# A change to a kernel

A Trainium2 kernel in Tile for eight cores. Each change is traced through the code before it is run; then its result is given, and at the end why.

## The inputs

From the reference program:

~~~python
D_MODEL = 1024
BATCH = 1
SEQ = 512
DEPTH = 2
N_A = DEPTH // 2
N_B = DEPTH - N_A
POOL_WINDOWS = (2, 4, 8, 16)
POOL_GROUPS = len(POOL_WINDOWS)
GC = D_MODEL // POOL_GROUPS
N_HEADS = 16
HEAD_DIM = D_MODEL // N_HEADS
D_FF = 4 * D_MODEL
Q_BLOCK = 128
EPS = 1e-6
kernel_name = "yoco_pool_stickbreak_trunk"
_drawn_inputs = setup_float32
def setup_float32(seed: int = 0) -> dict:
    key = jax.random.key(0)
    ks = jax.random.split(key, 16)
    D, HD = D_MODEL, N_HEADS * HEAD_DIM
    nrm = lambda k, shape, fan_in: jax.random.normal(k, shape, jnp.float32) * (fan_in ** -0.5)
    gain = lambda k, shape: 1.0 + 0.05 * jax.random.normal(k, shape, jnp.float32)
    return {
        "x": jax.random.normal(ks[0], (BATCH, SEQ, D), jnp.float32),
        "pool_w": nrm(ks[1], (N_A, POOL_GROUPS, GC, GC), GC),
        "pool_scale": 0.5 + jax.random.uniform(ks[2], (N_A, D), jnp.float32),
        "w_q": nrm(ks[3], (N_B, D, HD), D),
        "w_kv": nrm(ks[4], (D, 2 * HD), D),
        "kv_norm_g": gain(ks[5], (D,)),
        "w_o": nrm(ks[6], (N_B, HD, D), HD),
        "w_up": nrm(ks[7], (DEPTH, D, D_FF), D),
        "w_down": nrm(ks[8], (DEPTH, D_FF, D), D_FF),
        "mix_pre_g": gain(ks[9], (DEPTH, D)),
        "mix_post_g": gain(ks[10], (DEPTH, D)),
        "mlp_pre_g": gain(ks[11], (DEPTH, D)),
        "mlp_post_g": gain(ks[12], (DEPTH, D)),
    }
def setup_float32(seed=0):
    import zlib
    import numpy as np
    out = dict(_drawn_inputs(seed))
    spreads = {}
    factors = {}
    for name, (base, spread) in spreads.items():
        noise = np.random.default_rng([zlib.crc32(name.encode()), seed]).standard_normal(out[name].shape)
        drawn = base * np.exp(spread * noise) if base else spread * noise
        out[name] = __import__('jax').numpy.asarray(drawn.astype(out[name].dtype))
    for name, factor in factors.items():
        out[name] = (out[name] * factor).astype(out[name].dtype)
    return out
def setup_inputs():
    return {k: jnp.asarray(v).astype(jnp.bfloat16) for k, v in setup_float32(0).items()}
~~~

## The kernel

This version passes the check below.

~~~python
import ml_dtypes
import numpy as np
import concourse.bass as bass
from concourse import mybir
from concourse.expressions_rust import smax
BF = mybir.dt.bfloat16
F32 = mybir.dt.float32
ACTF = mybir.ActivationFunctionType
ALU = mybir.AluOpType
AX = ("core_a", "core_b", "hbm")
D, S, TC, NC = 1024, 512, 16, 4
EPS = 1e-6
NEG = -1e30
WINDOWS = (2, 4, 8, 16)
def input_shard_spec():
    return {
        "w_q": (None, None, AX),
        "w_o": (None, AX, None),
        "w_up": (None, None, AX),
        "w_down": (None, AX, None),
    }
def _band_table():
    tab = np.zeros((8, 128, 5, 64), np.float32)
    for r in range(8):
        for c in range(NC):
            start = max(16 * r - 16, 0) if c == 0 else 128 * c + 16 * r - 16
            for i in range(TC):
                t = 128 * c + 16 * r + i
                col = c * 16 + i
                for g, w in enumerate(WINDOWS):
                    n = min(t + 1, w)
                    for s in range(t - n + 1, t + 1):
                        tab[r, c * 32 + s - start, g, col] += 1.0 / n
                    tab[r, c * 32 + t - start, g, col] -= 1.0
                tab[r, c * 32 + t - start, 4, col] = 1.0
    return tab.reshape(8, 128, 320).astype(ml_dtypes.bfloat16)
def _const_table():
    c = np.zeros((128, 5, 128), np.float32)
    k = np.arange(128)[:, None]
    m = np.arange(128)[None, :]
    c[:, 0] = k == m
    c[:, 1] = 1.0
    c[:, 2] = -1.0 * (k > m)
    c[:, 3] = -1.0
    c[:, 4] = np.where(k < m, 0.0, NEG)
    return c.reshape(128, 640).astype(ml_dtypes.bfloat16)
class Buf:
    def __init__(self, pool, shape, dtype, name, bufs=None):
        self.pool, self.shape, self.dtype, self.name, self.bufs = pool, shape, dtype, name, bufs
        self.tile, self.acc, self.users = None, [], []
        self.psum = name in ("mm", "z", "r", "o", "sm")
    @property
    def t(self):
        if self.tile is None:
            self.tile = self.pool.tile(self.shape, self.dtype, name=self.name, tag=self.name, bufs=self.bufs)
        return self.tile
class Op:
    def __init__(self, alts, g, rel, late, bias, lat):
        self.alts, self.g, self.rel, self.late, self.bias = alts, g, rel, late, bias
        self.lat = LAT[alts[0][0]] if lat is None else lat
        self.deps, self.bufs, self.succ = set(), [], []
        self.start = self.end = self.ins = None
LAT = {"PE": 0.2, "ACT": 0.14, "DVE": 0.14, "POOL": 0.15, "DMA": 0.3}
PRIO_TABLE = {
    'attn': {0: 262.12, 1: 245.47, 2: 163.06, 3: 108.19},
    'b1': {0: 319.92, 1: 330.75, 2: 396.75, 3: -208.66},
    'b1n': {0: 42.22, 1: 262.99, 2: 481.58, 3: 194.81},
    'b2': {0: 511.55, 1: 93.47, 2: 189.86, 3: 155.47},
    'dn0': {0: 127.38, 1: 77.16, 2: 36.48, 3: -79.14},
    'dn1': {0: -204.91, 1: -118.32, 2: -140.28, 3: 391.07},
    'dn2': {0: 172.22, 1: -88.77, 2: 79.67, 3: 3.08},
    'fin': {0: -85.89, 1: -183.91, 2: -23.16, 3: 226.93},
    'foldkv_norm_g0128': {0: -328.04},
    'foldmix_pre_g1128': {0: -55.11},
    'foldmlp_pre_g0512': {0: -50.18},
    'foldmlp_pre_g1512': {0: -112.38},
    'load': {0: -429.31, 1: -135.58},
    'n0': {0: -32.47, 1: -49.03, 2: -410.31, 3: -650.87},
    'pre': {0: -148.61, 1: -73.36, 2: -144.77, 3: -226.64},
    'qkv': {0: -185.91, 1: -86.66, 2: -215.15, 3: 137.90},
    'up0': {0: -111.20, 1: 297.41, 2: 63.38, 3: 63.99},
    'up1': {0: 137.01, 1: 618.85, 2: 67.84, 3: 59.15},
}
PRIO = {(st, c): v for st, row in PRIO_TABLE.items() for c, v in row.items()}
JOINT = ((("fin", 0), ("fin", 1)),)
class Sched:
    def __init__(self):
        self.ops, self.c, self.stage = [], 0, "n0"
    def at(self, stage, c):
        self.stage, self.c = stage, c
    def op(self, alts, r=(), w=(), rel=0.0, late=0.0, bias=0.0, lat=None):
        o = Op(alts, (self.stage, self.c), rel, late, bias, lat)
        for wr, lst in ((False, r), (True, w)):
            for k in lst:
                b, sub = k if isinstance(k, tuple) else (k, None)
                for s2, o2, w2 in b.acc:
                    both_pe = alts[0][0] == o2.alts[0][0] == "PE"
                    if o2 is not o and ((wr or w2) and (sub is None or s2 is None or sub == s2) or (b.psum and not both_pe)):
                        o.deps.add(o2)
                b.acc.append((sub, o, wr))
                if b not in o.bufs:
                    o.bufs.append(b)
                    b.users.append(o)
        self.ops.append(o)
        return o
    def prepare(self):
        for i, o in enumerate(self.ops):
            o.i = i
            for d in o.deps:
                d.succ.append(o)
            o.ring = [b for b in o.bufs if b.bufs]
        for o in reversed(self.ops):
            o.cp = min(a[1] for a in o.alts) + max((o.lat + s.late + s.cp for s in o.succ), default=0.0)
    def run(self, prio):
        for o in self.ops:
            o.end, o.left, o.t0 = None, len(o.deps), o.rel
            o.p = o.cp + o.bias + prio.get(o.g, 4.0 * (NC - 1 - o.g[1]) + (8.0 if o.g == ("n0", 0) else 0.0))
            for b in o.ring:
                b.live = False
        free = {e: 0.0 for e in LAT}
        rings = {}
        order = []
        ready = [o for o in self.ops if o.left == 0]
        while ready:
            best = None
            for o in ready:
                t0, ok = o.t0, True
                for b in o.ring:
                    if not b.live:
                        ring = rings.setdefault((id(b.pool), b.name), [])
                        if len(ring) >= b.bufs:
                            for u in ring[-b.bufs].users:
                                if u.end is None:
                                    ok = False
                                    break
                                if u.end + u.lat > t0:
                                    t0 = u.end + u.lat
                            if not ok:
                                break
                if not ok:
                    continue
                for eng, dur, fn in o.alts:
                    st = max(t0, free[eng])
                    key = (int(st * 10), -o.p, st + dur, o.i)
                    if best is None or key < best[0]:
                        best = (key, o, eng, st, dur, fn)
            assert best is not None, "no op can run"
            _, o, eng, st, dur, fn = best
            o.eng, o.start, o.end, o.fn = eng, st, st + dur, fn
            free[eng] = o.end
            for b in o.ring:
                if not b.live:
                    b.live = True
                    rings.setdefault((id(b.pool), b.name), []).append(b)
            ready.remove(o)
            order.append(o)
            for s in o.succ:
                s.left -= 1
                same = eng == "PE" and s.alts[0][0] == "PE"
                s.t0 = max(s.t0, o.end + (0.0 if same else o.lat) + s.late)
                if s.left == 0:
                    ready.append(s)
        assert len(order) == len(self.ops)
        order.sort(key=lambda o: o.start)
        self.makespan = max(o.end for o in order)
        return order
def _group_table():
    t = np.arange(64) // 4
    return (t[:, None] == t[None, :]).astype(np.float32)
def kernel(tc, ins, outs):
    nc = tc.nc
    PE, DVE, ACT, POOL, SP = nc.tensor, nc.vector, nc.scalar, nc.gpsimd, nc.sync
    out = outs[0]
    band_d = nc.inline_tensor(_band_table(), name="bandtab")
    const_d = nc.inline_tensor(_const_table(), name="consttab")
    group_d = nc.inline_tensor(_group_table(), name="grouptab")
    with (
        tc.sbuf_pool(name="const", bufs=1) as cp,
        tc.sbuf_pool(name="work", bufs=2) as wp,
        tc.psum_pool(name="pmm", bufs=3) as pmm,
        tc.psum_pool(name="pz", bufs=2) as pz,
        tc.psum_pool(name="pr", bufs=1) as pr,
        tc.psum_pool(name="po", bufs=1) as po,
        tc.psum_pool(name="psm", bufs=1) as psm,
    ):
        S = Sched()
        op = S.op
        def const(shape, dtype, name):
            return Buf(cp, shape, dtype, name)
        def work(shape, dtype, name, bufs=4):
            return Buf(wp, shape, dtype, name, 1 if name.endswith("48") else bufs)
        def pe(n, cols, fn, **k):
            return op([("PE", n * max(0.027, cols * 0.000515), fn)], **k)
        def act(n, fn, psum=False, **k):
            return op([("ACT", (0.05 if psum else 0.09) + n / 1200, fn)], **k)
        def dve(n, fn, rate=1, **k):
            return op([("DVE", 0.07 + n / 960 / rate, fn)], **k)
        def copy(n, out_, in_, **k):
            return op([
                ("ACT", 0.05 + n / 1200, lambda: ACT.copy(out_(), in_())),
                ("DVE", 0.07 + n / 960, lambda: DVE.tensor_copy(out_(), in_())),
            ], **k)
        pid = SP.partition_id()
        xh = const([128, D], BF, "xh")
        tab = const([128, 5, 64], BF, "tab")
        rb = const([128, 5, 64], BF, "rb")
        cst = const([128, 5, 128], BF, "cst")
        graw = const([80, 128], BF, "graw")
        poolw = const([128, 4, 2, 256], BF, "poolw")
        x2d = ins["x"][0]
        SP.dma_start(out=xh.t[32:96, :], in_=x2d[bass.ds(pid * 16 + 112, 256), :].rearrange("(c r) d -> c r d", r=128)[:, 0:32, :])
        SP.dma_start(out=xh.t[96:128, :], in_=x2d[bass.ds(pid * 16 + 368, 32), :])
        SP.dma_start(out=xh.t[0:32, :], in_=x2d[bass.ds(smax(pid * 16 - 16, 0), 32), :])
        SP.dma_start(out=tab.t[:], in_=band_d[bass.ds(pid, 1), :, :].rearrange("o k (g t) -> (o k) g t", g=5))
        row = 0
        gidx = {}
        POOL.dma_start(out=cst.t[:, 0:1, :], in_=const_d[:, 0:128].rearrange("p (a b) -> p a b", a=1))
        for i, (nm, n) in enumerate((("mix_pre_g", 2), ("pool_scale", 1), ("mix_post_g", 2), ("mlp_pre_g", 2), ("mlp_post_g", 2), ("kv_norm_g", 1))):
            src = ins[nm][:, :] if nm != "kv_norm_g" else ins[nm][:].unsqueeze(0)
            (ACT if i in (0, 1, 5) else POOL).dma_start(out=graw.t[row:row + 8 * n, :], in_=src.rearrange("l (k p) -> (l k) p", p=128))
            for l in range(n):
                gidx[nm, l] = row // 8 + l
            row += 8 * n
        ACT.preload_act_table_set("natural_log_exp_and_others")
        for g in range(4):
            SP.dma_start(out=poolw.t[:, g, :, :], in_=ins["pool_w"][0, g].rearrange("(k p) d -> p k d", p=128))
        for b, tm in ((xh, 4.55), (tab, 5.0), (graw, 5.3)):
            op([("DMA", 0.0, None)], w=[b], rel=tm - 0.3)
        op([("DMA", 0.0, None)], w=[(cst, 0)], rel=4.0)
        for g in range(4):
            op([("DMA", 0.0, None)], w=[(poolw, 2 * g), (poolw, 2 * g + 1)], rel=5.25 + 0.4 * g)
        wup = [const([128, 8, 512], BF, f"wup{l}") for l in range(2)]
        wdn = [const([128, 4, 1024], BF, f"wdn{l}") for l in range(2)]
        wq = const([128, 8, 128], BF, "wq")
        wk = const([128, 8, 128], BF, "wk")
        wv = const([128, 8, 128], BF, "wv")
        wo = const([128, 1024], BF, "wo")
        grp = const([64, 64], F32, "grp")
        gtok = const([64, 256], BF, "gtok")
        last_pe = []
        def gated(mk, t, early):
            def go():
                on = None
                if not early:
                    for o in last_pe:
                        if o.end <= S.now - 1.3:
                            on = o
                    x = S.exch
                    if x is not None:
                        src = max((d for d in x.deps if d.ins is not None), key=lambda d: d.end, default=None)
                        if src is not None and (on is None or src.end > on.end):
                            on = src
                d = mk()
                if on is not None:
                    tc.add_manual_dep(d.ins, on.ins.ins.name, mybir.DependencyInfo(mybir.DependencyClass.Sync, mybir.DependencyReason.DATA), reason="weights follow exchanges")
            return go
        def load(b, sub, mk, t, dur, early=False):
            op([("DMA", dur, gated(mk, t, early))], w=[b] if sub is None else [(b, k) for k in sub], rel=t, bias=0.0 if early else -10.0, lat=0.9)
        def up_src(l, i):
            return ins["w_up"][l].rearrange("(k p) f -> p k f", p=128)[:, 2 * i:2 * i + 2, :]
        def dn_src(l, i):
            return ins["w_down"][l].rearrange("(k p) f -> p k f", p=128)[:, i:i + 1, :]
        kvv = ins["w_kv"][:, :].rearrange("(k p) f -> p k f", p=128)
        def ld_up(l, t, early=False):
            for i in range(4):
                load(wup[l], (2 * i, 2 * i + 1), lambda i=i: SP.dma_start(out=wup[l].t[:, 2 * i:2 * i + 2, :], in_=up_src(l, i)), t, 0.79, early)
        def ld_dn(l, t, early=()):
            for i in range(4):
                load(wdn[l], (i,), lambda i=i: SP.dma_start(out=wdn[l].t[:, i:i + 1, :], in_=dn_src(l, i)), t if i in early or not early else 11.0, 0.79, i in early)
        ident, ntri, nones, mneg = (cst.t[:, i, :] for i in (0, 2, 3, 4))
        ones = cp.tile([128, 128], BF, name="ones")[:]
        zeros = cp.tile([128, 128], BF, name="zeros")[:]
        epst = cp.tile([128, 1], F32, name="epst")
        kz = [const([128, 2, 128], BF, f"kz{c}") for c in range(NC)]
        vz = [const([128, 384], BF, f"vz{c}") for c in range(NC)]
        qs = [const([128, 128], BF, f"qs{c}") for c in range(NC)]
        DVE.memset(zeros, 0.0)
        DVE.memset(epst[:], EPS)
        DVE.memset(ones, 1.0)
        ocol = cp.tile([128, 1], BF, name="ocol")[:]
        DVE.memset(ocol, 1.0 / 128)
        for c in range(NC):
            DVE.memset(kz[c].t[:], 0.0)
            DVE.memset(vz[c].t[:], 0.0)
        def hall(n):
            return [const([128, 8, 8, TC], BF, f"{n}{c}") for c in range(NC)]
        ag_dst = [hall(f"agd{s}_") for s in range(3)]
        rs_src = [hall(f"rss{s}_") for s in range(2)]
        rs_src.append(rs_src[0])
        rs_dst = [hall(f"rsd{s}_") for s in range(3)]
        rg = [const([128, 8, TC], BF, f"rg{c}") for c in range(NC)]
        fin = [const([64, 8, 256], BF, f"fin{c}") for c in range(NC)]
        fo = [const([64, 256], BF, f"fo{c}") for c in range(NC)]
        xt = [const([64, 256], BF, f"xt{c}") for c in range(NC)]
        shared = [b.t[:] for grp in (*ag_dst, *rs_dst) for b in grp] + [b.t[:] for b in fin + rg]
        gT = const([128, 10, 8], F32, "gT")
        def gcol(nm, l, dt):
            return gT.t[:, gidx[nm, l], dt:dt + 1]
        def gain(nm, l, n):
            return gT.t[:, gidx[nm, l], :].unsqueeze(2).broadcast_to([128, 8, n])
        joint, outs_ = {}, []
        def exchange(dst, sub, dst_ap, src, src_ap, kb, srcs=None, **pat):
            key = next((k for k in JOINT if (S.stage, S.c) in k), None)
            if key:
                joint.setdefault(key, [0, None, 0, []])[0] += 1
            def go():
                j = joint[key] if key else [1, None, 0, []]
                if j[1] is None:
                    j[1] = next(S.sems)
                j[2] += S.cc.remote_dma_broadcast_einops(dst_ap(), src_ap(), remote_sem=j[1], **pat)
                j[3].append(dst_ap())
                if len(j[3]) == j[0]:
                    S.cc.wait_inc(j[1], j[2], acquire=j[3])
            e = op([("DMA", kb / 351.0, go)], r=srcs or ([src] if sub is None else [(src, sub)]), w=[(dst, sub)], late=0.5)
            e.is_exch = True
        def fold8(sq, n):
            part = work([128, n], BF, f"part{n}", 2)
            def red():
                with nc.allow_low_precision("partial sums of squares"):
                    return DVE.tensor_reduce(part.t[:], sq.t[:].rearrange("p d t -> p t d"), mybir.AxisListType.X, ALU.add)
            dve(8 * n, red, r=[sq], w=[part])
            return part
        def sumsq(sq, n, lhs=None, E=None, pre=True):
            part = fold8(sq, n) if pre else None
            sps = Buf(psm, [128, n], F32, "sm", 1)
            def go():
                if E is not None:
                    PE.matmul(sps.t[:], lhsT=ones, rhs=E[0].t[:, E[1]], start=True, stop=False)
                if pre:
                    return PE.matmul(sps.t[:], lhsT=ones, rhs=part.t[:], start=E is None, stop=True)
                for dt in range(8):
                    m = PE.matmul(sps.t[:], lhsT=ones if lhs is None else lhs.t[:, dt, :], rhs=sq.t[:, dt, :], start=dt == 0 and E is None, stop=dt == 7)
                return m
            pe((1 if pre else 8) + (E is not None), n, go, r=[part if pre else sq] + ([lhs] if lhs else []) + ([E[0]] if E else []), w=[sps])
            return sps
        def rsq(src, n, direct=False, dt=F32):
            ln, r = work([128, n], F32, f"ln{n}"), work([128, n], dt, f"rr{n}" if dt == F32 else "rb")
            if direct:
                act(n, lambda: ACT.activation(ln.t[:], src.t[:], ACTF.Ln, scale=1.0 / D), r=[src], w=[ln])
            else:
                act(n, lambda: ACT.activation(ln.t[:], src.t[:], ACTF.Ln, bias=epst[:], scale=1.0 / D), r=[src], w=[ln])
            act(n, lambda: ACT.activation(r.t[:], ln.t[:], ACTF.Exp, scale=-0.5), r=[ln], w=[r])
            return r
        def bc(r, n):
            return r.t[:].unsqueeze(1).broadcast_to([128, 8, n])
        def square(m, mk, n, **k):
            sq = work([128, 8, n], BF, f"sq{n}")
            act(8 * n, lambda: ACT.activation(sq.t[:], m(), ACTF.Square), True, r=[mk], w=[sq], **k)
            return sq
        def post(m, mk, g, gk, n, E=None, lhs=None, rel=0.0):
            q, t = work([128, 8, n], F32, f"q{n}"), work([128, 8, n], F32, f"t{n}")
            sq = square(m, mk, n, rel=rel)
            dve(8 * n, lambda: DVE.tensor_tensor(q.t[:], m(), g(), ALU.mult), r=[mk, gk], w=[q], rel=rel + 1.1)
            r = rsq(sumsq(sq, n, lhs, E, lhs is None), n, E is not None)
            for k, c in enumerate(cuts(n)):
                dve(8 * (c.stop - c.start), lambda c=c: DVE.tensor_tensor(t.t[:, :, c], q.t[:, :, c], bc(r, n)[:, :, c], ALU.mult), r=[q, r], w=[(t, k)], bias=-3.0 * k)
            return t
        def cuts(n):
            return [slice(0, 16), slice(16, n)] if n > 16 else [slice(0, n)]
        def epsterm(h, n, k=1):
            sq, v, E = work([128, 8, n], BF, f"sqe{n}"), work([128, n], F32, f"ve{n}"), work([128, k * n], BF, f"E{k}_{n}", 4)
            act(8 * n, lambda: ACT.activation(sq.t[:], h.t[:], ACTF.Square), r=[h], w=[sq])
            sps = sumsq(sq, n)
            dve(n, lambda: DVE.tensor_scalar(v.t[:], sps.t[:], 1.0 / D, EPS, ALU.mult, ALU.add), r=[sps], w=[v])
            vb = (lambda: v.t[:].unsqueeze(2).broadcast_to([128, n, k]))
            dve(k * n, lambda: DVE.scalar_tensor_tensor(E.t[:].rearrange("p (n k) -> p n k", k=k), vb(), EPS * D / 128, vb(), ALU.mult, ALU.mult), r=[v], w=[E])
            return E
        def addres(xb, xs, t, n, send):
            h, x1 = work([128, 8, n], BF, f"h{n}"), work([128, 8, n], F32, f"x1_{n}", 9 if n == TC else 1)
            for k, c in enumerate(cuts(n)):
                dve(8 * (c.stop - c.start), lambda c=c: DVE.tensor_tensor(h.t[:, :, c], xb.t[:, :, xs][:, :, c], t.t[:, :, c], ALU.add), r=[xb, (t, k)], w=[(h, k)], bias=-3.0 * k)
            send(h)
            dve(8 * n, lambda: DVE.tensor_tensor(x1.t[:], xb.t[:, :, xs], t.t[:], ALU.add), r=[xb, t], w=[x1])
            return x1, epsterm(h, n)
        X = [None] * NC
        E = [None] * NC
        full = slice(0, TC)
        def up(l, c, nb):
            S.at(f"up{l}", c)
            hb = ag_dst[2 * l][c]
            u, ur = work([128, 4, 128], BF, "u"), work([128, 4, 128], BF, "ur")
            per = 4 // nb
            for b in range(nb):
                ps = Buf(pmm, [128, per, 128], F32, "mm", 3)
                halves = [(0, range(4)), (1, range(4, 8))] if l == 1 or c == 0 else [(None, range(8))]
                for half, kts in halves:
                    for i in range(per):
                        def go(m=per * b + i, i=i, ps=ps, kts=kts):
                            for kt in kts:
                                mm = PE.matmul(ps.t[:, i, :], lhsT=wup[l].t[:, kt, m * 128:m * 128 + 128], rhs=hb.t[:, :, kt, :], start=kt == 0 and (i == 0 or len(kts) == 8), stop=kt == 7, skip_group_check=len(kts) < 8)
                            return mm
                        pe(len(kts), 128, go, r=[(hb, half)] + [(wup[l], k) for k in kts], w=[(ps, i)])
                sl = slice(per * b, per * b + per)
                act(128 * per, lambda sl=sl, ps=ps: ACT.activation(ur.t[:, sl, :], ps.t[:], ACTF.Relu), True, r=[ps], w=[(ur, b)])
                dve(128 * per, lambda sl=sl: DVE.tensor_tensor(u.t[:, sl, :], ur.t[:, sl, :], ur.t[:, sl, :], ALU.mult), 2, r=[(ur, b)], w=[(u, k) for k in range(per * b, per * b + per)])
            return u
        def down(st, c, wb, w, ub, u, nk, sizes=(4, 4), groups=None):
            S.at(f"dn{st}", c)
            src, dst = rs_src[st][c], rs_dst[st][c]
            groups = groups or [list(range(nk))]
            slot = (lambda k: 2 * (k % 4) + k // 4) if st == 2 else (lambda k: k)
            def view(base, n):
                if st < 2:
                    return src.t[:, :, base:base + n, :].rearrange("p s d t -> p d s t")
                tj = src.t[:].rearrange("p s d t -> p s (d t)").rearrange("p s (i t j) -> p s i t j", i=2, j=4)
                return tj[:, :, base // 4, :, base % 4:base % 4 + n].rearrange("p s t d -> p d s t")
            banks, base = [], 0
            for n in sizes:
                banks.append((base, n, Buf(pmm, [128, n, 128], F32, "mm", 3)))
                base += n
            for gi, kts in enumerate(groups):
                for base, n, ps in banks:
                    step = 2 if nk > 1 else 4
                    for h in range(0, n, step):
                        def go(base=base, ps=ps, h=h, kts=kts, step=step, n=n):
                            for m in range(h, min(h + step, n)):
                                for kt in kts:
                                    first = (m == 0 and kt == 0) if len(groups) > 1 else kt == 0
                                    mm = PE.matmul(ps.t[:, m, :], lhsT=w(kt, slot(base + m) * 128), rhs=u(kt), start=first, stop=kt == nk - 1, skip_group_check=len(groups) > 1)
                            return mm
                        pe(min(step, n - h) * len(kts), 128, go, r=[(ub, k) for k in kts] + [wb], w=[(ps, h)])
            for bi, (base, n, ps) in enumerate(banks):
                copy(128 * n,
                     lambda base=base, n=n: view(base, n),
                     lambda ps=ps: ps.t[:].rearrange("p d (s t) -> p d s t", s=8),
                     r=[ps], w=[(src, base)])
                if base + n in (4, 8):
                    dp = (base + n) // 4 - 1
                    sl = slice(4 * dp, 4 * dp + 4)
                    exchange(dst, dp, lambda sl=sl: dst.t[:, :, sl, :], src, lambda sl=sl: src.t[:, :, sl, :], 128, srcs=[(src, b) for b, _, _ in banks if b // 4 == dp], rearrange="R p S d t -> S p R d t")
        def mlp(l, c):
            last = l == 1 and c == NC - 1
            u = up(l, c, 2 if last else 1)
            down(2 * l, c, wdn[l], lambda kt, o: wdn[l].t[:, kt, o:o + 128], u, lambda kt: u.t[:, kt, :], 4,
                 sizes=(4, 2, 2) if last else (4, 4), groups=[[0, 1], [2, 3]] if last else None)
        def tree(st, c, i, levels):
            src, n = rs_dst[st][c], 8
            sl = slice(4 * i, 4 * i + 4)
            for _ in range(levels):
                n //= 2
                if (st, c, n) not in trees:
                    trees[st, c, n] = work([128, n, 8, TC], BF, f"pa{n}", 2)
                dst = trees[st, c, n]
                dve(64 * n, lambda src=src, dst=dst, n=n: DVE.tensor_tensor(dst.t[:, :, sl, :], src.t[:, 0:n, sl, :], src.t[:, n:2 * n, sl, :], ALU.add), 2, r=[(src, i)], w=[(dst, i)])
                src = dst
            return src, n
        trees = {}
        def reduce(st, c):
            red = work([128, 8, TC], F32, "red", 2)
            for i in range(2):
                sl = slice(4 * i, 4 * i + 4)
                src, n = tree(st, c, i, 2)
                dve(64, lambda sl=sl, src=src: DVE.tensor_tensor(red.t[:, sl, :], src.t[:, 0, sl, :], src.t[:, 1, sl, :], ALU.add), r=[(src, i)], w=[(red, i)])
            return red
        def b1(c):
            S.at("b1", c)
            red = reduce(0, c)
            xb, xs = X[c]
            t = post(lambda: red.t[:], red, lambda: gain("mlp_post_g", 0, TC), gT, TC, E[c])
            h, x1 = work([128, 8, TC], BF, f"h{TC}"), work([128, 8, TC], F32, f"x1_{TC}", 9)
            dve(128, lambda: DVE.tensor_tensor(h.t[:], xb.t[:, :, xs], t.t[:], ALU.add), r=[xb, t], w=[h])
            gather(ag_dst[1][c], h, True)
            dve(128, lambda: DVE.tensor_tensor(x1.t[:], xb.t[:, :, xs], t.t[:], ALU.add), r=[xb, t], w=[x1])
            X[c] = (x1, full)
            S.at("b1n", c)
            sq = work([128, 8, TC], BF, f"sqe{TC}")
            act(128, lambda: ACT.activation(sq.t[:], x1.t[:], ACTF.Square), r=[x1], w=[sq])
            r = rsq(sumsq(sq, TC), TC, dt=BF)
            exchange(rg[c], None, lambda: rg[c].t[:], r, lambda: r.t[:], 32, repeat="R p t -> S p R t")
        def gather(dst, h, kr=False):
            for k in range(2):
                ks = slice(4 * k, 4 * k + 4)
                exchange(dst, k, lambda ks=ks: dst.t[:, ks, :, :] if kr else dst.t[:, :, ks, :], h, lambda ks=ks: h.t[:, ks, :], 128, srcs=[h], repeat="R p k t -> S p k R t" if kr else "R p k t -> S p R k t")
        def b2(c):
            S.at("b2", c)
            red = reduce(1, c)
            t = post(lambda: red.t[:], red, lambda: gain("mix_post_g", 1, TC), gT, TC)
            xb, xs = X[c]
            h, xp = work([128, 8, TC], BF, f"h{TC}"), work([128, 2, TC, 4], BF, "xp")
            dve(128, lambda: DVE.tensor_tensor(h.t[:], xb.t[:, :, xs], t.t[:], ALU.add), r=[xb, t], w=[h])
            gather(ag_dst[2][c], h)
            S.at("pre", c)
            perm = (lambda a: a.rearrange("p (j i) t -> p i t j", i=2))
            dve(128, lambda: DVE.tensor_tensor(xp.t[:], perm(xb.t[:, :, xs]), perm(t.t[:]), ALU.add), r=[xb, t], w=[xp])
            E[c] = epsterm(h, TC, 4)
            tp = Buf(pmm, [64, 2, 128], BF, "mm", 3)
            def go():
                for i in range(2):
                    mm = PE.transpose(tp.t[:, i, :], xp.t[:, i, :, :].rearrange("p t j -> p (t j)"), ident)
                return mm
            pe(3.6, 128, go, r=[xp, (cst, 0)], w=[tp])
            copy(256, lambda: xt[c].t[:], lambda: tp.t[:].rearrange("p i f -> p (i f)"), r=[tp], w=[xt[c]])
        def qkv(c):
            S.at("qkv", c)
            hb = ag_dst[1][c]
            ps, pv, rv = Buf(pmm, [128, 2, 128], F32, "mm", 3), Buf(pmm, [128, 128], F32, "mm", 3), Buf(psm, [128, 1], F32, "sm", 1)
            rc = work([128, 1], F32, "rc")
            for half in range(2):
                kts = range(4 * half, 4 * half + 4)
                for i, w in enumerate((wk, wq)):
                    def go(i=i, w=w, kts=kts):
                        for kt in kts:
                            mm = PE.matmul(ps.t[:, i, :], lhsT=w.t[:, kt, :], rhs=hb.t[:, kt, :, :], start=kt == 0 and i == 0, stop=kt == 7, skip_group_check=True)
                        return mm
                    pe(4, 128, go, r=[(hb, half)] + [(w, k) for k in kts], w=[(ps, i)])
                def gv(kts=kts):
                    for kt in kts:
                        mm = PE.matmul(pv.t[:], lhsT=hb.t[:, kt, :, :], rhs=wv.t[:, kt, :], start=kt == 0, stop=kt == 7)
                    return mm
                pe(4, 128, gv, r=[(hb, half)] + [(wv, k) for k in kts], w=[pv])
            rr = rg[c].t[:].rearrange("p r t -> p (r t)")
            pe(6, 1, lambda: PE.matmul(rv.t[:], lhsT=rr, rhs=ocol, start=True, stop=True), r=[rg[c]], w=[rv])
            dve(1, lambda: DVE.tensor_copy(rc.t[:], rv.t[:]), r=[rv], w=[rc])
            def ekq():
                DVE.tensor_tensor(kz[c].t[0:64, 0, :], ps.t[0:64, 0, :], rr[0:64], ALU.mult)
                DVE.tensor_tensor(kz[c].t[64:128, 1, :], ps.t[64:128, 0, :], rr[64:128], ALU.mult)
                return DVE.scalar_tensor_tensor(qs[c].t[:], ps.t[:, 1, :], 0.125, rr, ALU.mult, ALU.mult)
            op([("DVE", 0.6, ekq)], r=[ps, rg[c]], w=[kz[c], qs[c]])
            vo = (lambda: vz[c].t[:].rearrange("p (h x) -> p h x", x=192)[:, :, 0:64])
            vi = (lambda: pv.t[:].rearrange("p (h x) -> p h x", x=64))
            op([("DVE", 0.2, lambda: DVE.tensor_scalar(vo(), vi(), rc.t[:], None, ALU.mult)),
                ("ACT", 0.17, lambda: ACT.activation(vo(), vi(), ACTF.Copy, scale=rc.t[:]))], r=[pv, rc], w=[vz[c]])
        def attn(c):
            S.at("attn", c)
            sps = {}
            ob = Buf(po, [128, 128], F32, "o", 1)
            for top in range(c, -1, -2):
                js = [j for j in (top, top - 1) if j >= 0]
                nb = len(js)
                w = 256 * nb
                zt = Buf(pz, [128, 2, 2, 128], F32, "z", 2)
                tz, e, sp, a = work([128, 2, 2, 128], F32, "tz", 3), work([128, 2, 2, 128], F32, "e", 3), work([128, 2, 2, 128], BF, "sp", 6), work([128, 2, 2, 128], BF, "a", 3)
                def gz(js=js, zt=zt):
                    first = True
                    for b, j in enumerate(js):
                        for h in range(2):
                            mm = PE.matmul(zt.t[:, b, h, :], lhsT=kz[j].t[:, h, :], rhs=qs[c].t[:], start=first, stop=False, skip_group_check=True)
                            first = False
                        if j == c:
                            mm = PE.matmul(zt.t[:, b, :, :], lhsT=ident, rhs=mneg.unsqueeze(1).broadcast_to([128, 2, 128]), start=False, stop=False, skip_group_check=True)
                    return mm
                pe(1, w + (256 if top == c else 0), gz, r=[kz[j] for j in js] + [qs[c], cst], w=[zt])
                dve(w, lambda zt=zt, tz=tz, nb=nb: DVE.tensor_scalar(tz.t[:, 0:nb], zt.t[:, 0:nb], 30.0, None, ALU.min), r=[zt], w=[tz])
                act(w, lambda tz=tz, e=e, nb=nb: ACT.activation(e.t[:, 0:nb], tz.t[:, 0:nb], ACTF.Exp), r=[tz], w=[e])
                act(w, lambda e=e, nb=nb: ACT.activation(e.t[:, 0:nb], e.t[:, 0:nb], ACTF.Ln, bias=1.0), w=[e])
                dve(w, lambda zt=zt, e=e, sp=sp, nb=nb: DVE.tensor_tensor(sp.t[:, 0:nb], zt.t[:, 0:nb], e.t[:, 0:nb], ALU.max), r=[zt, e], w=[sp])
                dve(w, lambda zt=zt, e=e, tz=tz, nb=nb: DVE.tensor_tensor(zt.t[:, 0:nb], tz.t[:, 0:nb], e.t[:, 0:nb], ALU.subtract), r=[e, tz], w=[zt])
                for b, j in enumerate(js):
                    sps[j] = (sp, b)
                def gt(js=js, zt=zt, nb=nb):
                    for b, j in enumerate(js):
                        for jj in range(c, j, -1):
                            s, sb = sps[jj]
                            PE.matmul(zt.t[:, b, :, :], lhsT=nones, rhs=s.t[:, sb, :, :], start=False, stop=False, skip_group_check=True)
                        s, sb = sps[j]
                        mm = PE.matmul(zt.t[:, b, :, :], lhsT=ntri, rhs=s.t[:, sb, :, :], start=False, stop=b == nb - 1, skip_group_check=True)
                    return mm
                nmm = sum(c - j + 1 for j in js)
                pe(nmm, 256, gt, r=[sps[jj][0] for jj in range(js[-1], c + 1)] + [cst], w=[zt])
                act(w, lambda zt=zt, a=a, nb=nb: ACT.activation(a.t[:, 0:nb], zt.t[:, 0:nb], ACTF.Exp), True, r=[zt], w=[a])
                def ga(js=js, a=a):
                    for b, j in enumerate(js):
                        for h in range(2):
                            mm = PE.matmul(ob.t[:], lhsT=vz[j].t[:, 128 * h:128 * h + 128], rhs=a.t[:, b, h, :], start=j == c and h == 0, stop=j == 0 and h == 1, skip_group_check=True)
                    return mm
                pe(2 * nb, 128, ga, r=[a] + [vz[j] for j in js], w=[ob])
            o = work([128, 128], BF, "ob")
            copy(128, lambda: o.t[:], lambda: ob.t[:], r=[ob], w=[o])
            down(1, c, wo, lambda kt, f: wo.t[:, f:f + 128], o, lambda kt: o.t[:], 1)
        def final(c):
            S.at("fin", c)
            tail = c == NC - 1
            red = Buf(pmm, [64, 2, 128], F32, "mm", 3)
            for i in range(2):
                sb, nr = tree(2, c, i, 0 if tail else 3)
                def go(i=i, sb=sb, nr=nr):
                    for R in range(nr):
                        mm = PE.matmul(red.t[:, i, :], lhsT=sb.t[:, R, 4 * i:4 * i + 4, :].rearrange("p j t -> p (j t)"), rhs=ident, start=R == 0, stop=R == nr - 1)
                    return mm
                pe(nr + 1.6, 128, go, r=[(sb, i), (cst, 0)], w=[(red, i)])
            sqj, ss, q = work([64, 2, 128], BF, "sqj", 2), work([64, 1], F32, "ssj", 2), work([64, 2, 128], F32, "qj", 2)
            act(300, lambda: ACT.activation(sqj.t[:], red.t[:], ACTF.Square, accum_out=ss.t[:]), True, r=[red], w=[sqj, ss])
            dve(256, lambda: DVE.tensor_tensor(q.t[:], red.t[:], gtok.t[:].rearrange("p (i f) -> p i f", i=2), ALU.mult), r=[red, gtok], w=[q])
            sps = Buf(psm, [64, 1], F32, "sm", 1)
            eb = E[c]
            def gs():
                PE.matmul(sps.t[:], lhsT=eb.t[:], rhs=ones[:, 0:1], start=True, stop=False)
                return PE.matmul(sps.t[:], lhsT=grp.t[:], rhs=ss.t[:], start=False, stop=True)
            pe(10, 1, gs, r=[ss, grp, eb], w=[sps])
            ln, r = work([64, 1], F32, "lnt"), work([64, 1], F32, "rrt")
            act(1, lambda: ACT.activation(ln.t[:], sps.t[:], ACTF.Ln, scale=1.0 / D), r=[sps], w=[ln])
            act(1, lambda: ACT.activation(r.t[:], ln.t[:], ACTF.Exp, scale=-0.5), r=[ln], w=[r])
            dve(256, lambda: DVE.scalar_tensor_tensor(fo[c].t[:], q.t[:].rearrange("p i f -> p (i f)"), r.t[:], xt[c].t[:], ALU.mult, ALU.add), r=[q, r, xt[c]], w=[fo[c]])
            n = 2 if tail else 1
            for k in range(n):
                ps_, ts = slice(64 // n * k, 64 // n * (k + 1)), slice(TC // n * k, TC // n * (k + 1))
                exchange(fin[c], k, lambda ps_=ps_: fin[c].t[ps_, :, :], fo[c], lambda ps_=ps_: fo[c].t[ps_, :], 256 // n, srcs=[fo[c]], repeat="R p f -> S p R f")
                def wr(ps_=ps_, ts=ts):
                    o = out[0, c * 128:c * 128 + 128, :].rearrange("(r t) d -> r t d", r=8)[:, ts, :]
                    SP.dma_start(out=o.rearrange("r t (j x) -> (t j) r x", j=4), in_=fin[c].t[ps_, :, :])
                def late_wr(wr=wr):
                    outs_.append(wr)
                    j = next((joint[k] for k in JOINT if ("fin", c) in k), None)
                    if j is None or len(j[3]) == j[0]:
                        while outs_:
                            w = outs_.pop(0)
                            w()
                op([("DMA", 0.73 / n, late_wr)], r=[(fin[c], k)], late=1.2)
        gps = Buf(po, [128, 128], F32, "o", 1)
        pe(1, 80, lambda: PE.matmul(gps.t[:, 0:80], lhsT=graw.t[:], rhs=cst.t[0:80, 0, 0:80], start=True, stop=True), r=[graw, (cst, 0)], w=[gps])
        dve(80, lambda: DVE.tensor_copy(gT.t[:].rearrange("p a b -> p (a b)"), gps.t[:, 0:80]), r=[gps], w=[gT])
        sqd, sqd2 = (wk.t[:, 4 * i:4 * i + 4, :].rearrange("p a b -> p (a b)") for i in range(2))
        ss, st, r0 = const([128, 2], F32, "ss"), const([128, 1], F32, "st"), const([128, 1], F32, "r0")
        sb0 = const([128, 1], F32, "sb0")
        act(700, lambda: ACT.activation(sqd, xh.t[:, 0:512], ACTF.Square, accum_out=ss.t[:, 0:1]), r=[xh], w=[(wk, 0), (ss, 0)])
        dve(512, lambda: DVE.scalar_tensor_tensor(sqd2, xh.t[:, 512:1024], 1.0, xh.t[:, 512:1024], ALU.mult, ALU.mult, accum_out=ss.t[:, 1:2]), r=[xh], w=[(wk, 4), (ss, 1)])
        dve(1, lambda: DVE.tensor_scalar(sb0.t[:], ss.t[:, 1:2], 1.0 / D, EPS, ALU.mult, ALU.add), r=[(ss, 1)], w=[sb0])
        act(100, lambda: ACT.activation(st.t[:], ss.t[:, 0:1], ACTF.Ln, bias=sb0.t[:], scale=1.0 / D), r=[sb0, (ss, 0)], w=[st])
        act(1, lambda: ACT.activation(r0.t[:], st.t[:], ACTF.Exp, scale=-0.5), r=[st], w=[r0])
        dve(64, lambda: DVE.tensor_copy(rb.t[:, 4, :], tab.t[:, 4, :]), r=[tab], w=[(rb, 1)])
        dve(256, lambda: DVE.tensor_scalar(rb.t[:, 0:4, :], tab.t[:, 0:4, :], r0.t[:], None, ALU.mult), 2, r=[tab, r0], w=[(rb, 0)])
        y = [const([128, 8, n], BF, f"y{n}") for n in (16, 48)]
        xr = [const([128, 8, n], F32, f"xr{n}") for n in (16, 48)]
        def mix(yp, dts, ts, n):
            for j, dt in enumerate(dts):
                g = dt // 2
                mm = PE.matmul(yp.t[:, j, :], lhsT=xh.t[:, dt * 128:dt * 128 + 128], rhs=rb.t[:, g::4 - g, ts], start=True, stop=True)
            return mm
        yp0 = Buf(pmm, [128, 8, 32], F32, "mm", 3)
        pe(8, 32, lambda: mix(yp0, range(8), slice(0, 16), 16), r=[xh, rb], w=[yp0])
        copy(128, lambda: y[0].t[:], lambda: yp0.t[:, :, 0:16], r=[yp0], w=[y[0]])
        copy(128, lambda: xr[0].t[:], lambda: yp0.t[:, :, 16:32], r=[yp0], w=[xr[0]], bias=-3.0)
        S.at("n0", 1)
        for b in range(2):
            yp = Buf(pz, [128, 4, 96], F32, "z", 2)
            pe(4, 96, lambda b=b, yp=yp: mix(yp, range(4 * b, 4 * b + 4), slice(16, 64), 48), r=[xh, rb], w=[yp])
            copy(192, lambda b=b: y[1].t[:, 4 * b:4 * b + 4, :], lambda yp=yp: yp.t[:, :, 0:48], r=[yp], w=[(y[1], b)], bias=-2.0)
            copy(192, lambda b=b: xr[1].t[:, 4 * b:4 * b + 4, :], lambda yp=yp: yp.t[:, :, 48:96], r=[yp], w=[(xr[1], b)], bias=-6.0, rel=9.2)
        S.at("n0", 0)
        pgm, ps2, psl = const([128, 8], F32, "pgm"), const([128, 8], F32, "ps2"), const([128, 8, 128], BF, "psl")
        dve(8, lambda: DVE.tensor_tensor(pgm.t[:], gT.t[:, gidx["pool_scale", 0], :], gT.t[:, gidx["mix_post_g", 0], :], ALU.mult), r=[gT], w=[pgm])
        dve(8, lambda: DVE.tensor_tensor(ps2.t[:], gT.t[:, gidx["pool_scale", 0], :], gT.t[:, gidx["pool_scale", 0], :], ALU.mult), r=[gT], w=[ps2])
        for dt in range(8):
            w = (lambda dt=dt: poolw.t[:, dt // 2, dt % 2, :])
            op([("DVE", 0.2, lambda dt=dt, w=w: DVE.tensor_scalar(w(), w(), gcol("mix_pre_g", 0, dt), None, ALU.mult)),
                ("ACT", 0.4, lambda dt=dt, w=w: ACT.activation(w(), w(), ACTF.Copy, scale=gcol("mix_pre_g", 0, dt)))], r=[gT], w=[(poolw, dt)])
        for dt in range(8):
            op([("DVE", 0.16, lambda dt=dt: DVE.tensor_scalar(psl.t[:, dt, :], ones, ps2.t[:, dt:dt + 1], None, ALU.mult)),
                ("ACT", 0.3, lambda dt=dt: ACT.activation(psl.t[:, dt, :], ones, ACTF.Copy, scale=ps2.t[:, dt:dt + 1])),
                ("POOL", 0.57, lambda dt=dt: POOL.tensor_scalar(psl.t[:, dt, :], ones, ps2.t[:, dt:dt + 1], None, ALU.mult))], r=[ps2], w=[(psl, dt)], bias=-3.0)
        def fold(w, n, nm, l, bias):
            S.at(f"fold{nm}{l}{n}", 0)
            for kt in range(8):
                eng = [("DVE", 0.27 if n == 512 else 0.165, lambda kt=kt: DVE.tensor_scalar(w.t[:, kt, :], w.t[:, kt, :], gcol(nm, l, kt), None, ALU.mult))]
                if bias == 0.0 and kt == 1:
                    eng = [("POOL", 1.54, lambda kt=kt: POOL.tensor_scalar(w.t[:, kt, :], w.t[:, kt, :], gcol(nm, l, kt), None, ALU.mult))]
                elif bias < 0.0 or kt == 7:
                    eng.append(("ACT", 0.62 if n == 512 else 0.3, lambda kt=kt: ACT.activation(w.t[:, kt, :], w.t[:, kt, :], ACTF.Copy, scale=gcol(nm, l, kt))))
                op(eng, r=[gT], w=[(w, kt)], bias=bias, late=0.0 if bias == 0.0 else 0.4, rel=10.7 if bias == 0.0 and kt == 7 else 0.0)
        mps = []
        for yi, n in enumerate((16, 48)):
            S.at("n0", yi)
            mp = Buf(pmm, [128, 8, n], F32, "mm", 3)
            for hh in range(2):
                def go(hh=hh, mp=mp, yi=yi):
                    for dt in range(4 * hh, 4 * hh + 4):
                        g, m = dt // 2, dt % 2
                        for k in range(2):
                            mm = PE.matmul(mp.t[:, dt, :], lhsT=poolw.t[:, g, k, m * 128:m * 128 + 128], rhs=y[yi].t[:, 2 * g + k, :], start=k == 0, stop=k == 1)
                    return mm
                pe(8, n, go, r=[(poolw, 4 * hh + i) for i in range(4)] + [y[0] if yi == 0 else (y[1], hh)], w=[(mp, hh)])
            mps.append(mp)
        def n0(lo, hi):
            n = 16 * (hi - lo)
            sl = slice(0, n)
            S.at("n0", lo)
            mp = mps[min(lo, 1)]
            t = post(lambda: mp.t[:], mp, lambda: pgm.t[:].unsqueeze(2).broadcast_to([128, 8, n]), pgm, n, lhs=psl, rel=9.3 if lo else 0.0)
            def send(h):
                for c in range(lo, hi):
                    S.c = c
                    i = 16 * (c - lo)
                    for k in range(2 if c == 0 else 1):
                        ks = slice(4 * k, 4 * k + 4) if c == 0 else slice(0, 8)
                        exchange(ag_dst[0][c], k if c == 0 else None, lambda c=c, ks=ks: ag_dst[0][c].t[:, :, ks, :], h, lambda i=i, ks=ks: h.t[:, ks, i:i + 16], 128 if c == 0 else 256, srcs=[(h, 1 if c > 1 else 0)], repeat="R p k t -> S p R k t")
                S.c = lo
            x1, e = addres(xr[min(lo, 1)], sl, t, n, send)
            for c in range(lo, hi):
                i = 16 * (c - lo)
                X[c], E[c] = (x1, slice(i, i + 16)), (e, slice(i, i + 16))
        S.at("n0", 0)
        junk = Buf(pr, [128, 128], F32, "r", 1)
        warms = []
        def warm(n, k, dur, t, step):
            def go():
                for _ in range(k):
                    m = PE.matmul(junk.t[:], lhsT=zeros, rhs=zeros, start=True, stop=True)
                return m
            for i in range(n):
                o = op([("PE", dur * k, go)], w=[junk], rel=t + step * i, bias=-200.0)
                o.deps = set(warms[-1:])
                warms.append(o)
        warm(11, 5, 0.107, 0.5, 0.535)
        warm(36, 2, 0.066, 6.5, 0.17)
        warm(96, 1, 0.066, 30.0, 0.35)
        ld_up(0, 5.85, True)
        S.at("load", 1)
        ld_dn(0, 5.9, (0, 1))
        fold(wup[0], 512, "mlp_pre_g", 0, 0.0)
        n0(0, 1)
        n0(1, 4)
        S.at("load", 0)
        T1 = 16.5
        load(cst, (1,), lambda: SP.dma_start(out=cst.t[:, 2:5, :], in_=const_d[:, 256:640].rearrange("p (a b) -> p a b", a=3)), T1, 0.3)
        qv = ins["w_q"][0].rearrange("(k p) f -> p k f", p=128)
        for w, src in ((wk, lambda k: kvv[:, k, bass.ds(pid * 128, 128)]), (wq, lambda k: qv[:, k, :]), (wv, lambda k: kvv[:, k, bass.ds(pid * 128 + 1024, 128)])):
            for i in range(2):
                load(w, range(4 * i, 4 * i + 4), lambda w=w, src=src, i=i: SP.dma_start(out=w.t[:, 4 * i:4 * i + 4, :], in_=src(slice(4 * i, 4 * i + 4))), T1, 0.75)
        load(wo, None, lambda: SP.dma_start(out=wo.t[:], in_=ins["w_o"][0]), T1, 0.79)
        load(grp, None, lambda: SP.dma_start(out=grp.t[:], in_=group_d[:, :]), T1, 0.06)
        g_src = ins["mlp_post_g"][1].rearrange("(j x) -> j x", j=4)
        load(gtok, None, lambda: SP.dma_start(out=gtok.t[:], in_=g_src.unsqueeze(0).broadcast_to([TC, 4, 256])), T1, 0.06)
        ld_up(1, T1)
        ld_dn(1, T1)
        fold(wk, 128, "kv_norm_g", 0, -25.0)
        fold(wq, 128, "mix_pre_g", 1, -25.0)
        fold(wv, 128, "kv_norm_g", 0, -25.0)
        fold(wup[1], 512, "mlp_pre_g", 1, -25.0)
        for c in range(NC):
            mlp(0, c)
        for c in range(NC):
            b1(c)
            qkv(c)
        for c in range(NC):
            attn(c)
            b2(c)
        for c in range(NC):
            mlp(1, c)
            final(c)
        S.prepare()
        nsem = sum(getattr(o, "is_exch", False) for o in S.ops) - sum(j[0] - 1 for j in joint.values())
        order = S.run(PRIO)
        E_ = mybir.EngineType
        with tc.collective(replica_groups=[list(range(8))], shared_outs=shared, sems=nsem) as cc:
            S.cc, S.sems, S.exch = cc, iter(cc.sems), None
            with tc.manual_schedule(engines={E_.PE, E_.Activation, E_.DVE, E_.Pool, E_.SP}):
                for o in order:
                    S.now = o.start
                    o.ins = o.fn() if o.fn else None
                    if o.eng == "PE":
                        last_pe.append(o)
                    if getattr(o, "is_exch", False):
                        S.exch = o
~~~

## The check

Each version is built for the chip and then run in the instruction-level simulator with its race detector on. The run must end, and the outputs must be finite and agree with the reference within bounds. A version can fail by a data race, a semaphore race, a deadlock, NaN or inf, wrong values, a read of memory that it has not written, or a refusal by the build. The simulator fills memory that was never written with NaN and refuses most reads of bytes that still belong to an earlier tile. Tile gives a tile its slot at its first write; tiles of one tag take their slots in the order in which the code first writes them, while other ready work may be reordered; a deadlock over slots is found when the kernel is built.

## Change 1, to the kernel above

~~~diff
--- before.py
+++ after.py
@@ -82,7 +82,7 @@
     'up1': {0: 137.01, 1: 618.85, 2: 67.84, 3: 59.15},
 }
 PRIO = {(st, c): v for st, row in PRIO_TABLE.items() for c, v in row.items()}
-JOINT = ((("fin", 0), ("fin", 1)),)
+JOINT = ((("b1", 0),), (("b1", 3),), (("b2", 2),), (("n0", 2), ("n0", 3)), (("b1", 1),), (("dn2", 0),), (("dn0", 0),), (("dn1", 3),))
 class Sched:
     def __init__(self):
         self.ops, self.c, self.stage = [], 0, "n0"
~~~

### Trace

1. One hunk: `JOINT` goes from the single group `fin 0 + fin 1` to eight groups.
   - Pairs of halves in one chunk: b1 0, b1 1 and b1 3 (`ag_dst[1]`), b2 2 (`ag_dst[2][2]`), dn0 0, dn1 3 and dn2 0 (`rs_dst`).
   - One pair of chunks: n0 2 with n0 3 (`ag_dst[0][2]`, `ag_dst[0][3]`).
   - fin 0 and fin 1 become separate. No shape, tag or bank changes.

2. Semaphore count. Exchanges: n0 2+1+1+1=5, dn0 8, b1 8, b1n 4, dn1 8, b2 8, dn2 8, fin 1+1+1+2=5, total 54. The old `nsem` was 53. Each new group holds two members, so `nsem`=54−8=46. `next(S.sems)` runs once per group (`if j[1] is None`): 8 groups plus 38 singles is 46. This closes exactly.

3. Does every group complete? `joint.setdefault(key, [0, None, 0, []])[0] += 1` counts while the ops are built, and `len(j[3]) == j[0]` is tested at emission. For b1 0, `gather` calls `exchange` twice under `S.at("b1", c)`, giving 2; the `rg` exchange comes after `S.at("b1n", c)` and stays single. For n0, `S.c = c` inside `send` yields (n0,2) and (n0,3), one each. dn0 0, dn2 0 and dn1 3 use sizes (4,4), so `base + n in (4, 8)` fires twice. Every wait is emitted.

4. Semaphore values: `j[2] +=` sums both broadcasts, and `wait_inc(j[1], j[2], acquire=j[3])` waits for the full sum with both destinations acquired. No intermediate value is waited for, which the Trainium skill's DMA page warns against when transfers share a semaphore. No ambiguous wait arises.

5. fin: `late_wr` now finds j None for chunks 0 and 1 and drains `outs_` at once. Each fin exchange has its own wait, emitted in its own `go` before its write op, which depends on it through `(fin[c], k)`. Closed.

6. Can a reader of the first member be emitted before the second member's `go`, where the wait now sits? `Sched` knows nothing of `JOINT`: a reader depends only on its own half. `order.sort(key=lambda o: o.start)` decides. A reader starts at least `lat` 0.3 + `late` 0.5 = 0.8 after its exchange ends, so the second exchange must start before then.

7. b1 0, 1, 3 and b2 2: both halves read one `h` and are ready together. Half 0 takes 128/351=0.365; half 1 can start at +0.365 and the half 0 reader not before +1.165. An intervening DMA op would need to cost 0.8; one load costs at most 0.79, and loads rank far below at about −429. Several exchanges would have to slip in. The window holds on the evident schedule.

8. n0 2/3: both read `(h, 1)`. Exchange 2 takes 0.73; its reader `up(0,2)` cannot start before another 0.8. Priority −650 puts chunk 3 below loads at −429, but those loads have rel `T1 = 16.5`, and the n0 post chain has rel 9.3, with `h` plausibly ready around 13. `ld_dn` pieces 2 and 3 are released at 11.0. The two exchanges then run back to back before 16.5. This is likely, not proved.

9. dn1 3: `nk`=1, so each bank is one op of 4×0.066=0.26; the second exchange is ready about 0.3 to 0.6 after the first. The 1.165 window holds with room.

10. dn0 0: each bank costs two ops of 8×0.066=0.527, so bank 1 trails bank 0 by 1.055, and so do the copies if uncontended. The reader `tree(0,0,0)` may start at +1.165. Margin 0.11. An up0 1 burst (297 against 127) between the banks would break it; however, up0 1 also outranks up0 0 and probably finishes before dn0 0 begins. A 0.79 load taken at +0.365 ends at +1.155, still before 1.165. Tight, but open.

11. dn2 0: the same 1.055 against 1.165. Its reader is at fin 0, priority −85.89, which a busy DVE tends to push later; dn2 0 is at 172. up1 1 at 618 could split the banks. Also open; the start times cannot be totalled from the printed lines without running the whole list scheduler.

12. Weighing: counts and values are exact, and joining only delays a wait. The riskiest access is the `tree` read of `rs_dst[0][0]` half 0, covered by `late=0.5` plus 0.3 against a 1.055 lag. If that order breaks, the read has no wait before it, which is a data race with the remote write. The nominal schedule keeps every wait ahead of its readers, so a narrow pass is forecast, with a data race as the alternative.

Verdict before the run: it passes the check (chance of passing: 52 in 100).

### Result

The version passed the check.

## Why change 1 passed

A near version failed with a data race:

~~~text
concourse.bass_interp.WorkerRaceCondition: Worker process crashed during simulation: 1 (exit code 1), 2 (exit code 1), 3 (exit code 1), 5 (exit code 1), 6 (exit code 1), 7 (exit code 1), 8 (exit code 1)
Worker 1 raised bass_rust.RaceCondition: Multi-core race on rsd2_1_183: prior op issued by core 0, current op issued by core 0 (detected on core 0)
READ(rsd2_1_183) without proper synchronization with prior op WRITE(rsd2_1_183) that updates collective_32_88 to 2, but this READ only waited on collective_32_88 >= 0.
[cut]
~~~

From that version to this one:

~~~diff
--- before.py
+++ after.py
@@ -83,5 +83,5 @@
 }
 PRIO = {(st, c): v for st, row in PRIO_TABLE.items() for c, v in row.items()}
-JOINT = ((("b1", 0),), (("b1", 3),), (("b2", 2),), (("n0", 2), ("n0", 3)), (("b1", 1),), (("dn2", 0),), (("dn0", 0),), (("dn2", 1),))
+JOINT = ((("b1", 0),), (("b1", 3),), (("b2", 2),), (("n0", 2), ("n0", 3)), (("b1", 1),), (("dn2", 0),), (("dn0", 0),), (("dn1", 3),))
 class Sched:
     def __init__(self):
~~~

The weakest place is a split wait. `go` sends each member of a group at once, but the `S.cc.wait_inc` line runs only when `len(j[3]) == j[0]`, in the last member's `go`. That call executes nothing: it declares that the semaphore will gain a count, and this core's later reads and writes of its `acquire` buffers wait for it, so a reader emitted between the members does not wait for that count. `Sched` does not know `JOINT`; `order.sort(key=lambda o: o.start)` alone decides.

The near version shows the failure. It grouped `("dn2", 1)`, and a READ of `rsd2_1_183` "only waited on collective_32_88 >= 0". Only a `tree` read emitted before the group's second exchange can lack the wait, since a half's own read depends on its exchange; likely it is half 0's, as the message does not name the half. Here `dn2 1` is single (`[1, None, 0, []]`), so each half declares its wait at once.

Its replacement, `dn1 3`, has `nk` 1: one PE op of 0.264 per bank, against two of 0.527 in `dn2 1`. Half 1 therefore lags about 0.4 to 0.5 uncontended, while a half 0 reader may start 0.665 after the first exchange starts (0.365 plus latency 0.3). `dn1 3` also ranks at 391.07, `dn2 1` at −88.77. Exact start times were not run apart from the pass. The other seven groups stand in both versions; the pass shows their readers come later.

On a chip. No chip run of this version is shown, and a pass in the simulator leaves that open.

The trace in hindsight. The forecast was right. Step 6 found the deciding mechanism, but "A reader starts at least `lat` 0.3 + `late` 0.5 = 0.8 after its exchange ends" is false: `run` adds `s.late`, the successor's, so the exchange's 0.5 delays the exchange itself; the figure is 0.3.

Step 7: "+1.165" is +0.665, and "would need to cost 0.8" is 0.3; "Several exchanges would have to slip in" is false too, since one exchange of 0.365 or one load of 0.75 would do. Step 8: "another 0.8" is 0.3. Step 9: "1.165 window" is 0.665. Step 10: "Margin 0.11" is −0.39, and "still before 1.165" fails against 0.665. Step 11 repeats "1.165". Step 12: "covered by `late=0.5` plus 0.3" is 0.3 alone.

Steps 8, 10 and 11 rested on guessed schedules; the pass settles their open doubts about n0 2/3, dn0 0 and dn2 0.

To carry over. When transfers are grouped under one wait declared at the last member, check that no reader of an earlier member is emitted before it, and check whose `late` the scheduler adds when measuring that window.
